# A change to a kernel

A Trainium2 kernel in Tile for eight cores. Each change is traced through the code before it is run; then its result is given, and at the end why.

## The inputs

From the reference program:

~~~python
D_MODEL = 2048
BATCH = 1
SEQ = 256
DEPTH = 1
SSD_WIDTH = D_MODEL
SSD_HEADDIM = 64
SSD_HEADS = SSD_WIDTH // SSD_HEADDIM
SSD_GROUPS = 4
SSD_STATE = 128
SSD_CONV_K = 3
SSD_CHUNK = 128
SC_WIDTH = D_MODEL
SC_GROUPS = 32
SC_CONV_K = 3
MIX_WIDTH = SSD_WIDTH + SC_WIDTH
XBC_WIDTH = SSD_WIDTH + 2 * SSD_GROUPS * SSD_STATE
IN_COLS = SSD_WIDTH + XBC_WIDTH + 2 * SSD_HEADS + 3 * SC_WIDTH
PEER_HEADS = 8
N_KEYS = 128
N_EXPERTS = N_KEYS * N_KEYS
PEER_TOPK = 16
D_QUERY = 512
PEER_TOKEN_BLOCK = 128
DEEPNORM_ALPHA = (2.0 * DEPTH) ** 0.25
DEEPNORM_BETA = (8.0 * DEPTH) ** -0.25
NORM_EPS = 1e-5
DT_MIN = 0.001
DT_MAX = 0.1
A_MIN = 1.0
A_MAX = 16.0
kernel_name = 'hymba_bissd_shortconv_peer_deepnorm_adaln'
_drawn_inputs = setup_float32
def setup_float32(seed: int = 0) -> dict:
    key = jax.random.key(0)
    ks = jax.random.split(key, 24)
    f32 = jnp.float32
    L = DEPTH
    def nrm(k, shape, std):
        return jax.random.normal(k, shape, f32) * std
    def dt_bias(k):
        dt = jnp.exp(jax.random.uniform(k, (L, SSD_HEADS), f32, math.log(DT_MIN), math.log(DT_MAX)))
        return dt + jnp.log(-jnp.expm1(-dt))
    return {
        'x': nrm(ks[0], (BATCH, SEQ, D_MODEL), 1.0),
        'c': nrm(ks[1], (BATCH, D_MODEL), 1.0),
        'w_ada': nrm(ks[2], (L, D_MODEL, 6 * D_MODEL), D_MODEL ** -0.5),
        'b_ada': nrm(ks[3], (L, 6 * D_MODEL), 0.01),
        'w_in': nrm(ks[4], (L, D_MODEL, IN_COLS), D_MODEL ** -0.5),
        'conv_ssd_w': nrm(ks[5], (L, SSD_CONV_K, XBC_WIDTH), SSD_CONV_K ** -0.5),
        'conv_ssd_b': nrm(ks[6], (L, XBC_WIDTH), 0.01),
        'dt_bias_f': dt_bias(ks[7]),
        'dt_bias_b': dt_bias(ks[8]),
        'a_log_f': jnp.log(jax.random.uniform(ks[9], (L, SSD_HEADS), f32, A_MIN, A_MAX)),
        'a_log_b': jnp.log(jax.random.uniform(ks[10], (L, SSD_HEADS), f32, A_MIN, A_MAX)),
        'd_skip': 1.0 + nrm(ks[11], (L, SSD_HEADS), 0.02),
        'ssd_norm_g': 1.0 + nrm(ks[12], (L, SSD_WIDTH), 0.02),
        'short_conv_w': nrm(ks[13], (L, SC_CONV_K, SC_WIDTH), SC_CONV_K ** -0.5),
        'sc_norm_g': 1.0 + nrm(ks[14], (L, SC_WIDTH), 0.02),
        'w_out': nrm(ks[15], (L, MIX_WIDTH, D_MODEL), DEEPNORM_BETA * MIX_WIDTH ** -0.5),
        'ln1_g': 1.0 + nrm(ks[16], (L, D_MODEL), 0.02),
        'ln1_b': nrm(ks[17], (L, D_MODEL), 0.01),
        'w_query': nrm(ks[18], (L, D_MODEL, PEER_HEADS * D_QUERY), D_MODEL ** -0.5),
        'sub_keys': nrm(ks[19], (L, PEER_HEADS, 2, N_KEYS, D_QUERY // 2), (D_QUERY // 2) ** -0.5),
        'expert_u': nrm(ks[20], (L, N_EXPERTS, D_MODEL), D_MODEL ** -0.5),
        'expert_v': nrm(ks[21], (L, N_EXPERTS, D_MODEL), DEEPNORM_BETA),
        'ln2_g': 1.0 + nrm(ks[22], (L, D_MODEL), 0.02),
        'ln2_b': nrm(ks[23], (L, D_MODEL), 0.01),
    }
def setup_float32(seed=0):
    import zlib
    import numpy as np
    out = dict(_drawn_inputs(seed))
    spreads = {}
    factors = {'conv_ssd_b': 6.164,
     'd_skip': 19.173,
     'ssd_norm_g': 3.68,
     'sc_norm_g': 3.991,
     'ln2_g': 7.794,
     'ln2_b': 16.216,
     'ln1_b': 2.725}
    for name, (base, spread) in spreads.items():
        noise = np.random.default_rng([zlib.crc32(name.encode()), seed]).standard_normal(out[name].shape)
        drawn = base * np.exp(spread * noise) if base else spread * noise
        out[name] = jnp.asarray(drawn.astype(out[name].dtype))
    for name, factor in factors.items():
        out[name] = (out[name] * factor).astype(out[name].dtype)
    return out
def setup_inputs():
    return {k: jnp.asarray(v).astype(jnp.bfloat16) for k, v in setup_float32(0).items()}
~~~

## The kernel

This version passes the check below. Parts that the changes do not touch are left out, as marked.

~~~python
import concourse.bass as bass
from concourse import mybir
from concourse.masks import make_identity
F32 = mybir.dt.float32
BF = mybir.dt.bfloat16
U32 = mybir.dt.uint32
ALU = mybir.AluOpType
ACT = mybir.ActivationFunctionType
AX = mybir.AxisListType
GROUPS = [list(range(8))]
NST = 7
ALPHA = 2.0 ** 0.25
# ... lines 13 to 24 left out
def _body(tc, ins, outs, dbg=None):
    nc = tc.nc
    V, S, G, T, SY = nc.vector, nc.scalar, nc.gpsimd, nc.tensor, nc.sync
    def dump(name, ap):
        if dbg and name in dbg:
            SY.dma_start(out=dbg[name][:], in_=ap)
    loads = []
    DEPTH = 3
    def after(i, j):
        tc.add_manual_dep(
            i.ins,
            j.ins.name,
            mybir.DependencyInfo(mybir.DependencyClass.Sync, mybir.DependencyReason.DATA),
            reason="bounded load queue",
        )
    def load(out, in_, gate=None):
# ... lines 41 to 47 left out
    def bc(ap, axis, shape):
        return ap.unsqueeze(axis).to_broadcast(shape)
    def gather(out_ap, in_ap, pattern, kind="repeat"):
        with tc.collective(replica_groups=GROUPS, shared_outs=[out_ap], sems=1) as cc:
            (recv,) = cc.sems
            inc = cc.remote_dma_broadcast_einops(out_ap, in_ap, remote_sem=recv, **{kind: pattern})
            cc.wait_inc(recv, inc, acquire=[out_ap])
    class Gathers:
        def __init__(self, *outs_):
            self.outs = outs_
        def __enter__(self):
            self.cm = tc.collective(replica_groups=GROUPS, shared_outs=list(self.outs), sems=len(self.outs))
            self.cc = self.cm.__enter__()
            self.incs = {}
            return self
        def send(self, n, in_ap, pattern, kind="repeat"):
            self.incs[n] = self.cc.remote_dma_broadcast_einops(self.outs[n], in_ap, remote_sem=self.cc.sems[n], **{kind: pattern})
        def __exit__(self, *exc):
            if exc[0] is None:
                for n in range(len(self.outs)):
                    self.cc.wait_inc(self.cc.sems[n], self.incs[n], acquire=[self.outs[n]])
            return self.cm.__exit__(*exc)
    from contextlib import ExitStack
    es = ExitStack()
    with es:
        pool = lambda n, b=1: es.enter_context(tc.sbuf_pool(name=n, bufs=b))
        cst = pool("cst")
# ... lines 75 to 77 left out
        ps = es.enter_context(tc.psum_pool(name="ps", bufs=1))
        eg = tc.sbuf_pool(name="early", bufs=2)
        tmp = eg.__enter__()
        def w8(name):
            return wp.tile([128, 16, 256], BF, name=name, tag="w8")
        def big(name, shape=(128, 8, 512)):
            return s8.tile(list(shape), BF, name=name, tag="s8")
        def mm(shape=(128, 512), dt=F32):
            return ps.tile(list(shape), dt, name="mm", tag="mm", bufs=4)
        def kload(t, src, gate=None):
            for h in range(2):
                g = gate[h] if isinstance(gate, tuple) else gate
                load(t[:, h * 8 : h * 8 + 8, :], src[h * 1024 : h * 1024 + 1024, :].rearrange("(k p) c -> p k c", p=128), g)
        def trp(shape, dt=BF):
            return ps.tile(list(shape), dt, name="tr", tag="tr", bufs=2)
        def sml(shape, dt=F32):
            return ps.tile(list(shape), dt, name="sm", tag="sm", bufs=2)
        crow = cst.tile([16, 128], BF, name="crow")
        SY.dma_start(out=crow[:], in_=ins["c"][0].rearrange("(k p) -> k p", p=128))
# ... lines 97 to 101 left out
        SY.dma_start(out=brow[:], in_=ins["b_ada"][0].rearrange("(m c) -> m c", m=6)[:, bass.ds(pid * 256, 256)])
        def ada(m, gate=None):
            t = w8(f"wa{m}")
            kload(t, ins["w_ada"][0][:, bass.ds(pid * 256 + m * 2048, 256)], gate)
            return t
        wa = {}
        for m in (1, 0):
            wa[m] = ada(m)
        load(x_sb[:, 1, :], ins["x"][0][128:256, :])
        idf = cst.tile([128, 128], F32, name="idf")
        make_identity(nc, idf[:])
        idb = cst.tile([128, 128], BF, name="idb")
        V.tensor_copy(idb[:], idf[:])
# ... lines 115 to 117 left out
        lrow = cst.tile([32, 256], BF, name="lrow")
        wdt = cst.tile([128, 16, 8], BF, name="wdt")
        cw, cb = ins["conv_ssd_w"][0], ins["conv_ssd_b"][0]
        own = bass.ds(pid * 256, 256)
        small = []
        def gl(out, in_):
            small.append(G.dma_start(out=out, in_=in_))
        for n, k in enumerate(("dt_bias_f", "dt_bias_b", "a_log_f", "a_log_b", "d_skip")):
            gl(rowt[:, 4 * n : 4 * n + 4], ins[k][:, bass.ds(pid * 4, 4)])
        SY.dma_start(out=vec[0:3, :], in_=cw[:, own])
        SY.dma_start(out=vec[3:4, :], in_=cb[own].unsqueeze(0))
        SY.dma_start(out=vec[9:12, 0:128], in_=cw[:, bass.ds(pid * 128 + 2048, 128)])
        SY.dma_start(out=vec[12:13, 0:128], in_=cb[bass.ds(pid * 128 + 2048, 128)].unsqueeze(0))
        SY.dma_start(out=vec[4:5, :], in_=ins["ssd_norm_g"][:, own])
        SY.dma_start(out=vec[5:8, :], in_=ins["short_conv_w"][0][:, own])
        SY.dma_start(out=vec[8:9, :], in_=ins["sc_norm_g"][:, own])
# ... lines 134 to 137 left out
        G.affine_select(out=mL, in_=mL, pattern=[[-1, 128]], compare_op=ALU.is_ge, fill=0.0, base=0, channel_multiplier=1)
        dm = cst.tile([128, 2, 128], BF, name="dm")
        V.tensor_scalar(dm[:], tri[:], -1.0, 1.0, ALU.mult, ALU.add)
        sel = cst.tile([24, 8], BF, name="sel")
        self_ = cst.tile([24, 8], F32, name="self_")
        V.tensor_tensor(self_[:], idf[0:24, 0:8], idf[0:24, 8:16], ALU.add)
        V.tensor_tensor(sel[:], self_[:], idf[0:24, 16:24], ALU.add)
        idbig = cst.tile([128, 128], BF, name="idbig")
        V.tensor_scalar(idbig[:], idf[:], 1.0e30, None, ALU.mult)
        onesb = cst.tile([128, 128], BF, name="onesb")
# ... lines 148 to 153 stand in the diff
        V.memset(blk[64:128, 64:128], 1.0)
        epsc = cst.tile([128, 3], F32, name="epsc")
        for n, e in enumerate((512 * EPS, 64 * EPS, EPS)):
            V.memset(epsc[:, n : n + 1], e)
        def rsqrt(out, in_, n):
            S.activation(out, in_, ACT.Ln, bias=epsc[:, n : n + 1])
            S.activation(out, out, ACT.Exp, scale=-0.5)
        E = mybir.EngineType
        es.enter_context(tc.manual_schedule(engines={E.PE, E.Activation, E.DVE}))
        pc = trp([128, 16])
        T.transpose(pc[:], crow[:], idb[0:16, 0:16])
# ... lines 165 to 168 left out
        S.activation(ce[:], ce[:], ACT.Exp, scale=-1.0)
        cd = cst.tile([128, 16], F32, name="cd")
        V.tensor_scalar(cd[:], ce[:], 1.0, None, ALU.add)
# ... lines 172 to 175 left out
        V.tensor_scalar(cn[:], cg[:], -1.0, 1.0, ALU.mult, ALU.add)
        V.tensor_tensor(ce[:], ce[:], cn[:], ALU.mult)
        V.tensor_tensor(ce[:], ce[:], cg[:], ALU.add)
# ... lines 179 to 182 left out
        V.tensor_tensor(sc2[:, :, 1], cs[:], sc2[:, :, 0], ALU.subtract)
        bT = cst.tile([128, 6, 2], F32, name="bT")
        pv = trp([128, 2, 6])
        for ct in range(2):
            T.transpose(pv[:, ct, :], brow[:, ct * 128 : ct * 128 + 128], idb[0:6, 0:6])
        V.tensor_copy(bT[:].rearrange("p m c -> p c m"), pv[:])
        def modcol(m, out):
            p = sml([128, 2, 2])
            for ct in range(2):
                for k in range(16):
                    T.matmul(p[:, ct, :], wa[m][:, k, ct * 128 : ct * 128 + 128], sc2[:, k, :], start=k == 0, stop=k == 15)
            t = cst.tile([128, 2], F32, name=f"modt{m}")
            V.tensor_reduce(t[:], p[:], AX.X, ALU.add)
            return V.scalar_tensor_tensor(out, t[:], 1.0 if m in (1, 4) else 0.0, bT[:, m, :], ALU.add, ALU.add)
        xT = big("xT", (128, 16, 256))
        def x_tr(t):
            for a8 in range(2):
                p = trp([128, 8, 128])
                for a in range(8):
                    T.transpose(p[:, a, :], x_sb[:, t, (a8 * 8 + a) * 128 : (a8 * 8 + a + 1) * 128], idb[:])
# ... lines 203 to 222 left out
        def win(name, pieces, gate=None):
# ... lines 224 to 233 left out
        for o, off in ((0, O_DT), (4, O_DT + 32)):
# ... lines 235 to 242 left out
        for a in range(16):
            R, ct = a // 2, a % 2
# ... lines 245 to 249 left out
        xown = cst.tile([128, 16, 32], F32, name="xown")
# ... lines 251 to 263 left out
        def proj(w, c0, n=128):
# ... lines 265 to 268 left out
        def silu(out, src, scale=1.0):
# ... lines 270 to 289 left out
        for ct in range(2):
# ... lines 291 to 323 left out
        wa[2] = ada(2)
        wo = []
        for half in range(2):
            t = w8(f"wo{half}")
            tv = t[:].rearrange("p a b -> p (a b)").rearrange("p (k d) -> p k d", k=4)
            for q in (1, 0):
                src = ins["w_out"][0][bass.ds(pid * 256 + q * 2048, 256), half * 1024 : half * 1024 + 1024]
# ... lines 331 to 393 left out
        pys = [ps.tile([128, 256], F32, name="py", tag="tr", bufs=2) for _ in range(2)]
# ... lines 395 to 412 left out
        def accum(h, d, mt):
            c, hh = h // 2, h % 2
            for k, (a, b, i, l) in enumerate(BLK[d]):
                T.matmul(
# ... lines 417 to 421 left out
                    skip_group_check=True,
# ... lines 423 to 426 left out
        for h in range(4):
            Ls = [decay(h, d) for d in range(2)]
            if h == 0:
                do_gc(0)
                pcb = mm((128, 2, 256))
                for i in range(2):
                    T.matmul(pcb[:, i, :], bcs[0][:, i * 128 : i * 128 + 128], bcs[1][:], start=True, stop=True)
                S.copy(cbm[:, 0, 0:256], pcb[:, 0, :])
                V.tensor_copy(cbm[:, 1, 128:384], pcb[:, 1, :])
                S.copy(cbm[:, 0, 256:384], pcb[:, 1, 128:256])
# ... lines 437 to 442 left out
            if h == 1:
                modcol(2, m3[:])
                gather(e3[:], m3[:], "R p f -> S p R f")
            if h % 2:
                c = h // 2
                yv = tmp.tile([128, 256], F32, name="yv")
                V.scalar_tensor_tensor(yv[:], xsf[:, c, :], dcol[:, c : c + 1], pys[c][:], ALU.mult, ALU.add)
                V.scalar_tensor_tensor(yg[:, c, :], yv[:], 0.5, sz[:, c, :], ALU.mult, ALU.mult)
                S.activation(ysq[:, c, :], yg[:, c, :], ACT.Square)
        S.preload_act_table_set("natural_log_exp_and_others")
        ev = lambda c: V.tensor_copy if c == "V" else S.copy
        ut, us_, utp = {}, {}, {}
        def u_load(ii, gate=None):
            us_[ii] = st.tile([128, 2048], BF, name="us", tag="st")
            load(us_[ii][:], ins["expert_u"][0][ii * 128 : ii * 128 + 128, :], gate)
        def u_trp(ii):
            utp[ii] = [trp([128, 8, 128]) for _ in range(2)]
            for hf in range(2):
                for a in range(8):
                    T.transpose(utp[ii][hf][:, a, :], us_[ii][:, (hf * 8 + a) * 128 : (hf * 8 + a + 1) * 128], idb[:])
        def u_ev(ii, engs):
            if ii % 2 == 0:
                ut[ii // 2] = wp.tile([128, 2, 16, 128], BF, name=f"ut{ii // 2}", tag="w8")
            for hf in range(2):
                ev(engs[hf])(ut[ii // 2][:, ii % 2, hf * 8 : hf * 8 + 8, :], utp[ii][hf][:])
        def u_tr(ii, engs):
            u_trp(ii)
            u_ev(ii, engs)
        def u_mm(ii):
            p = mm((128, 256))
            for a in range(16):
                T.matmul(p[:], ut[ii // 2][:, ii % 2, a, :], h2v(a), start=a == 0, stop=a == 15)
            S.activation(act[:, ii, :], p[:], ACT.Gelu)
        yn = tmp.tile([128, 4, 256], BF, name="yn", bufs=1)
        pss = sml([128, 2])
        for t in range(2):
            for c in range(2):
                T.matmul(pss[:, t : t + 1], ysq[:, c, t * 128 : t * 128 + 128], onesb[:, 0:1], start=c == 0, stop=c == 1)
        m2 = cst.tile([128, 2], F32, name="m2")
# ... lines 482 to 490 stand in the diff
        do_gb(1)
        kT = cst.tile([128, 4, 128], BF, name="kT")
        p = trp([128, 4, 128])
# ... lines 494 to 499 stand in the diff
        rsqrt(rs[:], ssp[:], 0)
        pq = mm((128, 512))
        for c in range(2):
            T.matmul(pq[:, c * 256 : c * 256 + 256], blk[:], sq[:, c, :], start=True, stop=True)
        rq = tmp.tile([128, 512], F32, name="rq", bufs=1)
        rsqrt(rq[:], pq[:], 1)
        u_trp(0)
        prs = mm((128, 256))
        for t in range(2):
            T.matmul(prs[:, t * 128 : t * 128 + 128], rs[:, t : t + 1].to_broadcast([128, 128]), idf[:], start=True, stop=True)
        for c in range(2):
# ... lines 511 to 664 stand in the diff
        rt = tmp.tile([16, 8, 3, 32], BF, name="rt", bufs=1)
        resbs = []
        ges = []
        def topk(tt):
            sc = scs[tt]
            tv = tmp.tile([128, 2, 16], F32, name="tv")
            ti = tmp.tile([128, 2, 16], U32, name="ti")
            for o in (0, 8):
                for j in range(2):
                    V.max(tv[:, j, o : o + 8], sc[:, j, :])
# ... lines 675 to 684 left out
            cand = tmp.tile([128, 16, 16], F32, name="cand")
            V.tensor_tensor(cand[:], bc(tv[:, 0, :], 2, [128, 16, 16]), bc(tv[:, 1, :], 1, [128, 16, 16]), ALU.add)
            yield
            cf = cand[:].rearrange("p a b -> p (a b)")
# ... lines 689 to 699 left out
            ges.append((sv, nm))
# ... lines 701 to 711 left out
            res = tmp.tile([128, 2, 16], F32, name="res")
            for j in range(2):
                V.tensor_tensor(eq[:, j], bc(abf[:, j, :], 1, [128, 16, 16]), io32[:, 0:16, 0:16], ALU.is_equal)
            yield
            V.tensor_tensor(eq[:], eq[:], bc(tif[:], 3, [128, 2, 16, 16]), ALU.mult)
            yield
            V.tensor_reduce(res[:], eq[:].rearrange("p j n k -> p j k n"), AX.X, ALU.add)
            resb = tmp.tile([128, 3, 16], BF, name="resb")
            resbs.append(resb)
# ... lines 721 to 739 stand in the diff
                ge = tmp.tile([128, 16], F32, name="ge")
# ... lines 741 to 759 stand in the diff
        def onehots(t8):
            o1 = tmp.tile([128, 128, 8], BF, name="o1")
            o2 = tmp.tile([128, 128, 8], BF, name="o2")
            row = lambda n: bc(rr[:, 32 * n + t8 * 8 : 32 * n + t8 * 8 + 8], 1, [128, 128, 8])
            i = V.tensor_tensor(o2[:], io32[:, :, 0:8], row(1), ALU.is_equal)
            V.tensor_tensor(o1[:], io32[:, :, 0:8], row(0), ALU.is_equal)
# ... lines 766 to 772 stand in the diff
            for t4 in range(2):
                t0 = t8 * 8 + t4 * 4
                p = mm((128, 4, 128))
                for n in range(4):
                    T.matmul(p[:, n, :], o2[:, :, t4 * 4 + n], o1[:, :, t4 * 4 + n], start=True, stop=True)
                S.copy(gs_[:, :, :, t0 : t0 + 4], p[:].rearrange("p n (s i) -> p s i n", s=8))
            if t8 == 3:
                gr = big("grecv", (128, 8, 16, 32))
# ... lines 781 to 794 stand in the diff
                        gate_g = i
                    nx += 1
        gated(15)
        dump("W", act[:])
# ... lines 799 to 890 stand in the diff
~~~

## The check

Each version is built for the chip and then run in the instruction-level simulator with its race detector on. The run must end, and the outputs must be finite and agree with the reference within bounds. A version can fail by a data race, a semaphore race, a deadlock, NaN or inf, wrong values, a read of memory that it has not written, or a refusal by the build. The simulator fills memory that was never written with NaN and refuses most reads of bytes that still belong to an earlier tile. Tile gives a tile its slot at its first write; tiles of one tag take their slots in the order in which the code first writes them, while other ready work may be reordered; a deadlock over slots is found when the kernel is built.

## Change 1, to the kernel above

~~~diff
--- before.py
+++ after.py
@@ -148,6 +148,8 @@
         V.memset(onesb[:], 1.0)
         onesm = cst.tile([128, 128], BF, name="onesm")
         V.memset(onesm[:], 1.0 / 2048)
+        onesn = cst.tile([128, 1], BF, name="onesn")
+        V.memset(onesn[:], -1.0 / 2048)
         blk = cst.tile([128, 128], BF, name="blk")
         V.memset(blk[:], 0.0)
         V.memset(blk[0:64, 0:64], 1.0)
@@ -482,9 +484,14 @@
         gate2 = V.tensor_copy(m2[:], pss[:])
         u_load(0)
         u_load(1)
-        wa[4] = ada(4, gate2)
-        wa[3] = ada(3)
-        for ii in range(2, 5):
+        wa[4] = ada(4)
+        wa[3] = ada(3, gate2)
+        wq = []
+        def wq_load(j, gate=None):
+            wq.append(w8(f"wq{j}"))
+            kload(wq[j], ins["w_query"][0][:, j * 256 : j * 256 + 256], gate)
+        wq_load(0)
+        for ii in range(2, 4):
             u_load(ii)
         e2 = cst.tile([128, 8, 2], F32, name="e2")
         gather(e2[:], m2[:], "R p f -> S p R f")
@@ -494,6 +501,11 @@
         for n in range(4):
             T.transpose(p[:, n, :], key[:, n // 2, (n % 2) * 128 : (n % 2) * 128 + 128], idb[:])
         V.tensor_copy(kT[:], p[:])
+        lT = cst.tile([128, 4, 16], F32, name="lT")
+        ln = lambda n: lT[:, n, :]
+        pl = sml([128, 2, 32], BF)
+        for ct in range(2):
+            T.transpose(pl[:, ct, :], lrow[:, ct * 128 : ct * 128 + 128], idb[0:32, 0:32])
         ssp = cst.tile([128, 2], F32, name="ssp")
         V.tensor_reduce(ssp[:], e2[:, bass.ds(grp * 2, 2), :].rearrange("p r t -> p t r"), AX.X, ALU.add)
         rs = cst.tile([128, 2], F32, name="rs")
@@ -511,154 +523,138 @@
             V.scalar_tensor_tensor(yn[:, c, :], yg[:, c, :], gsc[:, 0, c : c + 1], prs[:], ALU.mult, ALU.mult)
         for c in range(2):
             V.scalar_tensor_tensor(yn[:, 2 + c, :], ysc[:, c, :], gsc[:, 1, c : c + 1], rq[:, c * 256 : c * 256 + 256], ALU.mult, ALU.mult)
+        for ct in range(2):
+            V.tensor_copy(lT[:].rearrange("p n (r c) -> p c (n r)", c=2)[:, ct], pl[:, ct, :])
+        ga = cst.tile([128, 32], F32, name="ga")
+        V.tensor_scalar(ga[:].rearrange("p (n a) -> p n a", n=2), lT[:, 0:2, :], ALPHA, None, ALU.mult)
         u_ev(0, "VS")
         dump("yn", yn[:])
         m4 = cst.tile([128, 2, 2], F32, name="m4")
         e4 = cst.tile([128, 8, 4], F32, name="e4")
-        sm_ = big("smix", (128, 2, 8, 8, 32))
+        sm_ = big("smix", (128, 2, 8, 16, 16))
         rm = big("rmix", (128, 2, 8, 256))
         wops = {}
-        def wo_mm(a, ks):
-            if a not in wops:
-                wops[a] = mm((128, 256))
+        def wo_mm(h, a, ks):
+            if (h, a) not in wops:
+                wops[h, a] = mm((128, 128))
             for k in ks:
-                T.matmul(wops[a][:], wo[a // 8][:, k, (a % 8) * 128 : (a % 8) * 128 + 128], yn[:, k, :], start=k == 0, stop=k == 3)
-        def wo_out(a):
-            p = wops[a]
+                y = yn[:, k, :].rearrange("p (s h t) -> p h s t", s=8, h=2)[:, h]
+                T.matmul(wops[h, a][:], wo[a // 8][:, k, (a % 8) * 128 : (a % 8) * 128 + 128], y, start=k == 0, stop=k == 3)
+        def wo_out(h, a):
             g1c = e3[:, a // 2, a % 2 : a % 2 + 1]
-            o = sm_[:, a // 8, :, a % 8, :]
-            pv_ = p[:].rearrange("p (s t) -> p s t", s=8)
+            o = sm_[:, h, :, a, :]
+            pv_ = wops[h, a][:].rearrange("p (s t) -> p s t", s=8)
             if a % 2:
                 return V.tensor_scalar(o, pv_, g1c, None, ALU.mult)
             return S.activation(o, pv_, ACT.Copy, scale=g1c)
+        modcol(4, m4[:, 0, :])
         for a in range(3):
-            wo_mm(a, (0, 1))
-        with Gathers(rm[:, 0], e4[:], rm[:, 1]) as gx:
+            wo_mm(0, a, (0, 1))
+        with Gathers(rm[:, 0], e4[:]) as gx:
             for a in range(16):
-                wo_mm(a, (2, 3) if a < 3 else (0, 1, 2, 3))
-                gate3 = wo_out(a)
+                wo_mm(0, a, (2, 3) if a < 3 else (0, 1, 2, 3))
+                gate_a = wo_out(0, a)
                 if a == 7:
-                    gx.send(0, sm_[:, 0].rearrange("p s a t -> p s (a t)"), "R p S f -> S p R f", "rearrange")
-                    u_load(5, gate3)
-                    for n, m in enumerate((4, 3)):
-                        modcol(m, m4[:, n, :])
+                    modcol(3, m4[:, 1, :])
                     gx.send(1, m4[:].rearrange("p a b -> p (a b)"), "R p f -> S p R f")
-            gx.send(2, sm_[:, 1].rearrange("p s a t -> p s (a t)"), "R p S f -> S p R f", "rearrange")
-        wq = []
-        for j in range(2):
-            wq.append(w8(f"wq{j}"))
-            kload(wq[j], ins["w_query"][0][:, j * 256 : j * 256 + 256], gate3)
-        u_load(6)
+            gx.send(0, sm_[:, 0].rearrange("p s a t -> p s (a t)"), "R p S f -> S p R f", "rearrange")
+        wq_load(1, gate_a)
         eg.__exit__(None, None, None)
         tmp = es.enter_context(tc.sbuf_pool(name="late", bufs=2, reuse_waits="tile"))
         io32 = tmp.tile([128, 128, 16], BF, name="io32", tag="io32", bufs=1)
         G.iota(io32[:], pattern=[[1, 128], [0, 16]], base=0, channel_multiplier=0, allow_small_or_imprecise_dtypes=True)
-        class Norm:
-            def __init__(self, name, res):
-                self.res = res
-                self.v = tmp.tile([128, 16, 32], F32, name=name + "v", tag="lnv", bufs=1)
-                self.vb = tmp.tile([128, 16, 64], BF, name=name + "vb", tag="lnvb", bufs=2)
-                self.p = sml([128, 64])
-                self.mu = tmp.tile([128, 32], F32, name=name + "mu", tag="lnmu", bufs=1)
-                self.r = tmp.tile([128, 32], F32, name=name + "r", tag="lnr", bufs=1)
-            def put(self, src, a0, a1):
-                s = slice(a0, a1)
-                V.tensor_tensor(self.v[:, s], self.res[:, s], src, ALU.add)
-                S.activation(self.vb[:, s, 32:64], self.v[:, s], ACT.Square)
-                V.tensor_copy(self.vb[:, s, 0:32], self.v[:, s])
-            def stat(self, chunks, first, last):
-                for a in chunks:
-                    T.matmul(self.p[:], onesm[:], self.vb[:, a, :], start=first, stop=last and a == chunks[-1])
-                    first = False
-            def add(self, src, a0, a1):
-                self.put(src, a0, a1)
-                self.stat(range(a0, a1), a0 == 0, a1 == 16)
-            def stats(self):
-                p, mu, r = self.p, self.mu, self.r
-                V.tensor_copy(mu[:], p[:, 0:32])
-                V.tensor_tensor(r[:], mu[:], mu[:], ALU.mult)
-                V.tensor_tensor(r[:], p[:, 32:64], r[:], ALU.subtract)
-                rsqrt(r[:], r[:], 2)
-                return mu, r
-            def done(self):
-                v = self.v
-                mu, r = self.stats()
-                V.tensor_tensor(v[:], v[:], bc(mu[:], 1, [128, 16, 32]), ALU.subtract)
-                V.tensor_tensor(v[:], v[:], bc(r[:], 1, [128, 16, 32]), ALU.mult)
-                return v
-        act = big("act", (128, 16, 256))
-        lT = cst.tile([128, 4, 16], F32, name="lT")
-        ln = lambda n: lT[:, n, :]
         v16 = lambda ap: ap.rearrange("p (r c) -> p r c", c=2)
         mod4 = lambda n: e4[:, :, 2 * n : 2 * n + 2]
         g2_ = cst.tile([128, 16], F32, name="g2_")
         b2_ = cst.tile([128, 16], F32, name="b2_")
-        ga = cst.tile([128, 32], F32, name="ga")
-        pl = trp([128, 2, 32])
-        for ct in range(2):
-            T.transpose(pl[:, ct, :], lrow[:, ct * 128 : ct * 128 + 128], idb[0:32, 0:32])
-        for ct in range(2):
-            V.tensor_copy(lT[:].rearrange("p n (r c) -> p c (n r)", c=2)[:, ct], pl[:, ct, :])
-        V.tensor_scalar(ga[:].rearrange("p (n a) -> p n a", n=2), lT[:, 0:2, :], ALPHA, None, ALU.mult)
-        n1 = Norm("l1", xown[:])
-        for half in range(2):
-            psum8 = mm((128, 256))
+        act = big("act", (128, 16, 256))
+        v1 = tmp.tile([128, 2, 16, 16], F32, name="l1v", tag="lnv", bufs=1)
+        vb1 = tmp.tile([128, 2, 16, 32], BF, name="l1vb", tag="lnvb", bufs=2)
+        mr1 = tmp.tile([128, 2, 2, 16], F32, name="l1mr", bufs=1)
+        hm = tmp.tile([128, 2, 16, 16], BF, name="hm", bufs=1)
+        h2 = big("h2", (128, 16, 256))
+        h2h = lambda h: h2[:, 8 * h : 8 * h + 8, :]
+        h2v = lambda a: h2[:, :, a * 16 : a * 16 + 16]
+        B16 = [128, 16, 16]
+        psums, pst1 = {}, {}
+        def ln1_sum(h):
+            psums[h] = mm((128, 256))
             for R in range(8):
-                T.matmul(psum8[:], idb[:], rm[:, half, R, :], start=R == 0, stop=R == 7)
-            n1.add(psum8[:].rearrange("p (a t) -> p a t", a=8), half * 8, half * 8 + 8)
-            if half == 0:
-                u_tr(1, "VS")
-        V.tensor_tensor(v16(g2_[:]), v16(ln(0)), mod4(0), ALU.mult)
-        V.tensor_tensor(v16(b2_[:]), v16(ln(1)), mod4(0), ALU.mult)
-        V.tensor_tensor(v16(b2_[:]), v16(b2_[:]), mod4(1), ALU.add)
-        mu, r = n1.stats()
-        u_tr(2, "SS")
+                T.matmul(psums[h][:], idb[:], rm[:, h, R, :], start=R == 0, stop=R == 7)
+        def ln1_put(h):
+            V.tensor_tensor(v1[:, h], xown[:, :, h * 16 : h * 16 + 16], psums[h][:].rearrange("p (a t) -> p a t", a=16), ALU.add)
+            S.activation(vb1[:, h, :, 16:32], v1[:, h], ACT.Square)
+            V.tensor_copy(vb1[:, h, :, 0:16], v1[:, h])
+        def ln1_stat(h):
+            pst1[h] = sml([128, 32])
+            for a in range(16):
+                T.matmul(pst1[h][:], onesm[:], vb1[:, h, a, :], start=a == 0, stop=a == 15)
+        def ln1_out(h):
+            p, mu, r = pst1[h], mr1[:, h, 0, :], mr1[:, h, 1, :]
+            V.tensor_copy(mu, p[:, 0:16])
+            V.tensor_tensor(r, mu, mu, ALU.mult)
+            V.tensor_tensor(r, p[:, 16:32], r, ALU.subtract)
+            rsqrt(r, r, 2)
+            ht = tmp.tile(B16, F32, name="ht", tag="cand")
+            V.tensor_tensor(v1[:, h], v1[:, h], bc(mu, 1, B16), ALU.subtract)
+            V.tensor_tensor(ht[:], v1[:, h], bc(g2_[:], 2, B16), ALU.mult)
+            V.tensor_tensor(ht[:], ht[:], bc(r, 1, B16), ALU.mult)
+            i = V.tensor_tensor(hm[:, h], ht[:], bc(b2_[:], 2, B16), ALU.add)
+            gather(h2h(h), hm[:, h].rearrange("p a t -> p (a t)"), "R p f -> S p R f")
+            return i
+        for a in range(16):
+            wo_mm(1, a, (0, 1, 2, 3))
+            gate_b = wo_out(1, a)
+            if a == 11:
+                ln1_sum(0)
+            if a == 13:
+                ln1_put(0)
+                V.tensor_tensor(v16(g2_[:]), v16(ln(0)), mod4(0), ALU.mult)
+                V.tensor_tensor(v16(b2_[:]), v16(ln(1)), mod4(0), ALU.mult)
+                V.tensor_tensor(v16(b2_[:]), v16(b2_[:]), mod4(1), ALU.add)
+        gather(rm[:, 1], sm_[:, 1].rearrange("p s a t -> p s (a t)"), "R p S f -> S p R f", "rearrange")
+        u_load(4, gate_b)
+        ln1_stat(0)
+        u_tr(1, "SS")
+        gate_h = ln1_out(0)
+        u_load(5, gate_h)
+        u_load(6)
+        u_trp(2)
+        ln1_sum(1)
+        ln1_put(1)
+        u_ev(2, "SS")
+        ln1_stat(1)
         u_tr(3, "SS")
-        hm = tmp.tile([128, 16, 32], BF, name="hm", tag="hm", bufs=1)
-        ht = tmp.tile([128, 512], F32, name="ht", tag="scT", bufs=1)[:].rearrange("p (a t) -> p a t", a=16)
-        h2 = big("h2")
-        h2h = h2[:].rearrange("p r f -> p (r f)").rearrange("p (h r f) -> p h r f", h=2, r=8)
-        h2v = lambda a: h2h[:, a // 8, :, (a % 8) * 32 : (a % 8) * 32 + 32]
-        nv = n1.v[:]
-        V.tensor_tensor(nv, nv, bc(mu[:], 1, [128, 16, 32]), ALU.subtract)
-        with Gathers(h2h[:, 0], h2h[:, 1]) as gx:
-            for half in range(2):
-                s = slice(half * 8, half * 8 + 8)
-                V.tensor_tensor(nv[:, s], nv[:, s], bc(r[:], 1, [128, 8, 32]), ALU.mult)
-                V.tensor_tensor(ht[:, s], nv[:, s], bc(g2_[:, s], 2, [128, 8, 32]), ALU.mult)
-                gate4 = V.tensor_tensor(hm[:, s], ht[:, s], bc(b2_[:, s], 2, [128, 8, 32]), ALU.add)
-                gx.send(half, hm[:, s].rearrange("p a t -> p (a t)"), "R p f -> S p R f")
-        dump("hm", hm[:])
-        for ii in range(4, NST):
-            u_tr(ii, "SV")
+        gate4 = ln1_out(1)
         for ii in range(NST, 2 * NST):
             u_load(ii, gate4 if ii == NST else None)
-        x1a = tmp.tile([128, 16, 32], F32, name="x1a", bufs=1)
-        V.tensor_tensor(x1a[:], nv, bc(ga[:, 0:16], 2, [128, 16, 32]), ALU.mult)
-        V.tensor_tensor(x1a[:], x1a[:], bc(ga[:, 16:32], 2, [128, 16, 32]), ALU.add)
+        x1a = tmp.tile([128, 2, 16, 16], F32, name="x1a", bufs=1)
+        def residual():
+            for h in range(2):
+                V.tensor_tensor(x1a[:, h], v1[:, h], bc(mr1[:, h, 1, :], 1, B16), ALU.mult)
+                V.tensor_tensor(x1a[:, h], x1a[:, h], bc(ga[:, 0:16], 2, B16), ALU.mult)
+                V.tensor_tensor(x1a[:, h], x1a[:, h], bc(ga[:, 16:32], 2, B16), ALU.add)
         qh = tmp.tile([128, 4, 256], BF, name="qh", bufs=1)
         ql = tmp.tile([128, 4, 256], BF, name="ql", bufs=1)
         scT = tmp.tile([128, 512], F32, name="scT", tag="scT", bufs=1)[:].rearrange("p (j t) -> p j t", j=2)
-        def score(j):
-            p = mm((128, 256))
+        scs = []
+        cols = lambda h: slice(h * 128, h * 128 + 128)
+        def query(h, i):
+            p = mm((128, 128))
+            for a in range(16):
+                T.matmul(p[:], wq[i // 2][:, a, (i % 2) * 128 : (i % 2) * 128 + 128], h2h(h)[:, :, a * 16 : a * 16 + 16], start=a == 0, stop=a == 15)
+            S.copy(qh[:, i, cols(h)], p[:])
+            V.tensor_tensor(ql[:, i, cols(h)], p[:], qh[:, i, cols(h)], ALU.subtract)
+        def score(h, j):
+            p = mm((128, 128))
             for n in range(4):
                 i = 2 * j + n % 2
-                T.matmul(p[:], kT[:, i, :], (ql if n // 2 else qh)[:, i, :], start=n == 0, stop=n == 3)
-            (V.tensor_copy if j else S.copy)(scT[:, j, :], p[:])
-        for i in range(4):
-            p = mm((128, 256))
-            for a in range(16):
-                T.matmul(p[:], wq[i // 2][:, a, (i % 2) * 128 : (i % 2) * 128 + 128], h2v(a), start=a == 0, stop=a == 15)
-            S.copy(qh[:, i, :], p[:])
-            V.tensor_tensor(ql[:, i, :], p[:], qh[:, i, :], ALU.subtract)
-            if i == 2:
-                score(0)
-        score(1)
-        scs = []
-        for tt in range(2):
+                T.matmul(p[:], kT[:, i, :], (ql if n // 2 else qh)[:, i, cols(h)], start=n == 0, stop=n == 3)
+            S.copy(scT[:, j, cols(h)], p[:])
+        def scores(h):
             p = mm((128, 256))
             for j in range(2):
-                T.transpose(p[:, j * 128 : j * 128 + 128], scT[:, j, tt : 256 : 2], idf[:])
+                T.transpose(p[:, j * 128 : j * 128 + 128], scT[:, j, cols(h)], idf[:])
             sc = tmp.tile([128, 2, 128], F32, name="sc")
             S.copy(sc[:], p[:].rearrange("p (j k) -> p j k", j=2))
             scs.append(sc)
@@ -721,19 +717,41 @@
             yield
             V.tensor_copy(resb[:, 0:2, :], res[:])
             yield
-        for _ in zip(topk(0), topk(1)):
-            pass
+        def adv(g, n):
+            for _ in range(n):
+                next(g, None)
+        for i in range(4):
+            query(0, i)
+            if i == 2:
+                score(0, 0)
+        u_tr(4, "SS")
+        score(0, 1)
+        scores(0)
+        tk0 = topk(0)
+        u_tr(5, "SS")
+        for i in range(4):
+            query(1, i)
+            if i == 2:
+                score(1, 0)
+            adv(tk0, 2)
+        u_tr(6, "SS")
+        score(1, 1)
+        scores(1)
+        adv(tk0, 4)
+        tk1 = topk(1)
+        for _ in range(20):
+            adv(tk0, 1)
+            adv(tk1, 1)
         def unit(n, between=None):
             k = n + NST
             if k < 16:
-                u_tr(k, "SS" if k < 11 else "VS")
+                u_tr(k, "SS" if k < 10 else "VS")
                 if k + NST < 16:
                     u_load(k + NST)
             if between:
                 between()
             u_mm(n)
-        for ii in range(3):
-            unit(ii)
+        unit(0)
         def weights():
             for tt in range(2):
                 sv, nm = ges[tt]
@@ -741,19 +759,19 @@
                 S.activation(ge[:], sv[:], ACT.Exp, bias=nm[:, 0:1], accum_out=nm[:, 1:2])
                 V.reciprocal(nm[:, 1:2], nm[:, 1:2])
                 V.tensor_scalar(resbs[tt][:, 2, :], ge[:], nm[:, 1:2], None, ALU.mult)
-        unit(3, weights)
-        unit(4)
+        unit(1, weights)
+        unit(2)
         for tt in range(2):
             p = sml([16, 3, 128], BF)
             for n in range(3):
                 T.transpose(p[:, n, :], resbs[tt][:, n, :], idb[:])
-            V.tensor_copy(rt[:, :, :, tt : 32 : 2], p[:].rearrange("k n (s q) -> k n s q", s=8).rearrange("k n s q -> k s n q"))
+            V.tensor_copy(rt[:, :, :, tt * 16 : tt * 16 + 16], p[:].rearrange("k n (s q) -> k s n q", s=8))
         rr = tmp.tile([128, 96], BF, name="rr", bufs=1)
         gather(rr[:], rt[:].rearrange("k s n t -> k s (n t)"), "R k S f -> S (R k) f", "rearrange")
         wa[5] = ada(5)
         m5 = cst.tile([128, 2], F32, name="m5")
         e5 = cst.tile([128, 8, 2], F32, name="e5")
-        unit(5, lambda: modcol(5, m5[:]))
+        unit(3, lambda: modcol(5, m5[:]))
         gather(e5[:], m5[:], "R p f -> S p R f")
         gs_ = big("gsend", (128, 8, 16, 32))
         os_ = {}
@@ -766,7 +784,7 @@
             V.tensor_tensor(o1[:], o1[:], row(2), ALU.mult)
             os_[t8] = o1, o2
             return i
-        unit(6)
+        unit(4)
         gate_v = onehots(0)
         for t8 in range(4):
             o1, o2 = os_[t8]
@@ -781,14 +799,15 @@
                 gather(gr[:].rearrange("p r i t -> p r (i t)"), gs_[:].rearrange("p s i t -> p s (i t)"), "R p S f -> S p R f", "rearrange")
             else:
                 onehots(t8 + 1)
-            unit(7 + t8)
+            unit(5 + t8)
+        residual()
         def gated(ii):
-            o = act[:, ii, :].rearrange("p (r t) -> p r t", r=8)
-            return V.tensor_tensor(o, o, gr[:, :, ii, :], ALU.mult)
+            o = act[:, ii, :].rearrange("p (h r t) -> p h r t", h=2, r=8)
+            return V.tensor_tensor(o, o, gr[:, :, ii, :].rearrange("p r (h t) -> p h r t", h=2), ALU.mult)
         nx = 0
-        for ii in range(11, 16):
+        for ii in range(9, 16):
             unit(ii)
-            if ii >= 13:
+            if ii >= 12:
                 while nx < ii:
                     i = gated(nx)
                     if nx == 0:
@@ -799,92 +818,144 @@
         S.preload_act_table_set("natural_log_exp_and_others")
         fs = big("fs", (128, 4, 1024))
         fr = big("fr", (128, 4, 1024))
-        gbB = tmp.tile([128, 2, 512], BF, name="gbB", tag="io32", bufs=1)
+        gbB = tmp.tile([128, 2, 256], BF, name="gbB", tag="io32", bufs=1)
         gB, bB = gbB[:, 0], gbB[:, 1]
-        v2 = tmp.tile([128, 16, 32], F32, name="l2v", tag="lnv", bufs=1)
-        vbs = {}
-        vg = tmp.tile([128, 512], F32, name="vg", tag="scT", bufs=1)[:].rearrange("p (b a t) -> p b a t", b=4, a=4)
-        blocks = (0, 2, 4, 6, 1, 3, 5, 7)
-        pieces = ((0, 1), (2, 3), (4, 5), (6,), (7,))
-        view = lambda b, n: b[:, n // 2].rearrange("p (s f) -> p s f", s=8) if n < 6 else b[:, 3, (n - 6) * 512 : (n - 5) * 512].rearrange("p (s f) -> p s f", s=8)
-        pmu, pms = sml([128, 1]), sml([128, 1])
-        def collect(q):
-            blks = pieces[q]
-            w = 64 * len(blks)
-            p9 = mm((128, w))
-            for R in range(8):
-                T.matmul(p9[:], idb[:], view(fr, blks[0])[:, R, :], start=R == 0, stop=R == 7)
-            vb = vbs[q] = tmp.tile([128, 2, 2, 2, 4, 32], BF, name="l2vb", tag="lnvb", bufs=2)
-            for k, n in enumerate(blks):
-                v = blocks[n]
-                s = slice(2 * v, 2 * v + 2)
-                rp = bc(v2[:, s], 2, [128, 2, 4, 32])
-                V.tensor_tensor(v2[:, s], x1a[:, s], p9[:, k * 64 : k * 64 + 64].rearrange("p (a t) -> p a t", a=2), ALU.add)
-                S.activation(vb[:, k, 1], rp, ACT.Square)
-                V.tensor_copy(vb[:, k, 0], rp)
-            for n in blks:
-                v = blocks[n]
-                V.tensor_tensor(vg[:, 2 * (v % 2) : 2 * (v % 2) + 2, v // 2, :], v2[:, 2 * v : 2 * v + 2], bc(ln(2)[:, 2 * v : 2 * v + 2], 2, [128, 2, 32]), ALU.mult)
-        def collect_stat(q):
-            for k, n in enumerate(pieces[q]):
-                for o, pp in ((0, pmu), (1, pms)):
-                    for x in range(2):
-                        T.matmul(pp[:], vbs[q][:, k, o, x].rearrange("p a t -> p (a t)"), onesm[:, 0:1], start=n == 0 and x == 0, stop=n == 7 and x == 1)
-        pT = trp([128, 4, 128], F32)
-        def turn(b):
-            T.transpose(pT[:, b, :], vg[:, b].rearrange("p a t -> p (a t)"), idf[:])
-        for n, vch in enumerate(blocks):
-            vt = w8(f"vt{vch}")
-            kload(vt, ins["expert_v"][0][:, vch * 256 : vch * 256 + 256], {0: gate_v, 4: gate_g}.get(n))
-            if n == 6:
-                for t, k in ((gB, "ln2_g"), (bB, "ln2_b")):
-                    for a in range(4):
-                        SY.dma_start(out=t[a * 32 : a * 32 + 32, :], in_=ins[k][:, a * 512 : a * 512 + 512].to_broadcast([32, 512]))
+        v2 = tmp.tile([128, 2, 16, 16], F32, name="l2v", tag="lnv", bufs=1)
+        vg = tmp.tile([128, 512], F32, name="vg", tag="scT", bufs=1)[:].rearrange("p (h b a t) -> p h b a t", h=2, b=2, a=8)
+        vt = {}
+        for n in range(8):
+            vt[n] = w8(f"vt{n}")
+            kload(vt[n], ins["expert_v"][0][:, n * 256 : n * 256 + 256], {0: gate_v, 4: gate_g}.get(n))
+        for t, k in ((gB, "ln2_g"), (bB, "ln2_b")):
+            for a in range(8):
+                SY.dma_start(out=t[a * 16 : a * 16 + 16, :], in_=ins[k][:, a * 256 : a * 256 + 256].to_broadcast([16, 256]))
+        class Piece:
+            def __init__(self, tile, off, blks, hs):
+                self.blks, self.hs = blks, hs
+                self.X, self.H = 2 * len(blks), len(hs)
+                w = self.H * self.X * 16
+                self.w = w
+                self.src = fs[:, tile, off : off + 8 * w].rearrange("p (s f) -> p s f", s=8)
+                self.dst = fr[:, tile, off : off + 8 * w].rearrange("p (s f) -> p s f", s=8)
+                self.vb = {}
+            def put(self, n, dd, p):
+                x = 2 * self.blks.index(n) + dd
+                o = self.src.rearrange("p s (h x t) -> p s h x t", h=self.H, t=16)[:, :, :, x, :]
+                if self.H == 1:
+                    o = o[:, :, 0, :]
+                    i = p[:].rearrange("p (s t) -> p s t", s=8)
+                else:
+                    o = o.rearrange("p s h t -> p h s t")
+                    i = p[:].rearrange("p (h s t) -> p h s t", h=2, s=8)
+                a = 2 * n + dd
+                gc_ = e5[:, a // 2, a % 2 : a % 2 + 1]
+                if dd:
+                    V.tensor_scalar(o, i, gc_, None, ALU.mult)
+                else:
+                    S.activation(o, i, ACT.Copy, scale=gc_)
+            def collect(self):
+                X, H, h0, a0, v0 = self.X, self.H, self.hs[0], 2 * self.blks[0], self.blks[0]
+                p9 = mm((128, self.w))
+                for R in range(8):
+                    T.matmul(p9[:], idb[:], self.dst[:, R, :], start=R == 0, stop=R == 7)
+                V.tensor_tensor(v2[:, h0 : h0 + H, a0 : a0 + X, :], x1a[:, h0 : h0 + H, a0 : a0 + X, :], p9[:].rearrange("p (h x t) -> p h x t", h=H, x=X), ALU.add)
+                for h in self.hs:
+                    vb = self.vb[h] = tmp.tile([128, X, 2, 8, 16], BF, name="l2vb", tag="lnvb", bufs=2)
+                    v = v2[:, h, a0 : a0 + X, :]
+                    rp = bc(v, 2, [128, X, 8, 16])
+                    S.activation(vb[:, :, 1], rp, ACT.Square)
+                    V.tensor_copy(vb[:, :, 0], rp)
+                for h in self.hs:
+                    v = v2[:, h, a0 : a0 + X, :].rearrange("p (a b) t -> p a b t", b=2)
+                    g = ln(2)[:, a0 : a0 + X].rearrange("p (a b) -> p a b", b=2).unsqueeze(3).to_broadcast([128, X // 2, 2, 16])
+                    V.tensor_tensor(vg[:, h, :, v0 : v0 + X // 2, :].rearrange("p b a t -> p a b t"), v, g, ALU.mult)
+            def stat(self):
+                for h in self.hs:
+                    for x in range(self.X):
+                        for k in range(2):
+                            T.matmul(
+                                pst[:, 2 * h + k : 2 * h + k + 1],
+                                self.vb[h][:, x, k].rearrange("p a t -> p (a t)"),
+                                onesm[:, 0:1] if k else onesn[:],
+                                start=self.blks[0] == 0 and h == 0 and x == 0 and k == 0,
+                                stop=self.blks[-1] == 7 and x == self.X - 1,
+                                skip_group_check=True,
+                            )
+        pst = sml([128, 4])
+        pa0, pa1 = Piece(0, 0, (0, 1), (0, 1)), Piece(1, 0, (2, 3), (0, 1))
+        pb0, pb1 = Piece(2, 0, (4, 5), (0,)), Piece(2, 512, (6, 7), (0,))
+        pc0, pc1, pc2 = Piece(3, 0, (4, 5), (1,)), Piece(3, 512, (6,), (1,)), Piece(3, 768, (7,), (1,))
+        def vblock(n, piece):
             for dd in range(2):
-                a = vch * 2 + dd
-                p = mm((128, 256))
+                p = mm((128, 128 * piece.H))
+                c0 = 128 * piece.hs[0]
                 for ii in range(16):
-                    T.matmul(p[:], vt[:, ii, dd * 128 : dd * 128 + 128], act[:, ii, :], start=ii == 0, stop=ii == 15)
-                gc_ = e5[:, a // 2, a % 2 : a % 2 + 1]
-                x = ((n % 2) * 2 if n < 6 else 0) + dd
-                o = view(fs, n)[:, :, x * 32 : x * 32 + 32]
-                pv_ = p[:].rearrange("p (s t) -> p s t", s=8)
-                if a % 2:
-                    V.tensor_scalar(o, pv_, gc_, None, ALU.mult)
-                else:
-                    S.activation(o, pv_, ACT.Copy, scale=gc_)
-            if n % 2 == 1 or n == 6:
-                gather(view(fr, n), view(fs, n), "R p S f -> S p R f", "rearrange")
-            for at, q in ((3, 0), (5, 1), (6, 2), (7, 3)):
-                if n == at:
-                    collect(q)
-            for at, q in ((4, 0), (6, 1), (7, 2)):
-                if n == at:
-                    collect_stat(q)
-        collect_stat(3)
-        for b in range(2):
-            turn(b)
-        collect(4)
-        collect_stat(4)
-        for b in range(2, 4):
-            turn(b)
-        mr = tmp.tile([128, 4], F32, name="mr", bufs=1)
-        mu, r, nmr = mr[:, 0:1], mr[:, 1:2], mr[:, 2:3]
-        V.tensor_copy(mu, pmu[:])
-        V.tensor_tensor(r, mu, mu, ALU.mult)
-        V.tensor_tensor(r, pms[:], r, ALU.subtract)
-        rsqrt(r, r, 2)
-        V.scalar_tensor_tensor(nmr, mu, -1.0, r, ALU.mult, ALU.mult)
-        oa = big("oall")
-        ov = outs[0][0].rearrange("(r t) (a f) -> a t r f", r=8, a=4)
-        om = tmp.tile([128, 512], BF, name="om", bufs=1)
-        ub = tmp.tile([128, 512], F32, name="ub", tag="cand", bufs=2)
-        with Gathers(*[oa[:, :, hb * 256 : hb * 256 + 256] for hb in range(2)]) as gx:
-            for hb in range(2):
-                s = slice(hb * 256, hb * 256 + 256)
-                V.scalar_tensor_tensor(ub[:, s], gB[:, s], nmr, bB[:, s], ALU.mult, ALU.add)
-                V.scalar_tensor_tensor(om[:, s], pT[:, 2 * hb : 2 * hb + 2, :].rearrange("p b d -> p (b d)"), r, ub[:, s], ALU.mult, ALU.add)
-                gx.send(hb, om[:, s], "R p f -> S p R f")
-        for hb in range(2):
-            for a in range(4):
-                (SY if a % 2 else S).dma_start(out=ov[a][:, :, hb * 256 : hb * 256 + 256], in_=oa[a * 32 : a * 32 + 32, :, hb * 256 : hb * 256 + 256])
+                    T.matmul(p[:], vt[n][:, ii, dd * 128 : dd * 128 + 128], act[:, ii, c0 : c0 + 128 * piece.H], start=ii == 0, stop=ii == 15)
+                piece.put(n, dd, p)
+        def send(piece):
+            gather(piece.dst, piece.src, "R p S f -> S p R f", "rearrange")
+        oa = big("oall", (128, 2, 8, 256))
+        ov = outs[0][0].rearrange("(r h t) (a f) -> h a t r f", r=8, h=2, a=8)
+        om = tmp.tile([128, 2, 256], BF, name="om", bufs=1)
+        pTs = {}
+        def turn(h):
+            pTs[h] = trp([128, 2, 128], F32)
+            for b in range(2):
+                T.transpose(pTs[h][:, b, :], vg[:, h, b].rearrange("p a t -> p (a t)"), idf[:])
+        def ln2_out(h):
+            mr = tmp.tile([128, 4], F32, name="mr")
+            r = mr[:, 2:3]
+            V.tensor_copy(mr[:, 0:2], pst[:, 2 * h : 2 * h + 2])
+            V.scalar_tensor_tensor(r, mr[:, 0:1], mr[:, 0:1], mr[:, 1:2], ALU.mult, ALU.subtract)
+            S.activation(r, r, ACT.Ln, bias=epsc[:, 2:3], scale=-1.0)
+            S.activation(r, r, ACT.Exp, scale=-0.5)
+            tb = tmp.tile([128, 256], F32, name="tb", tag="cand")
+            V.scalar_tensor_tensor(tb[:], gB, mr[:, 0:1], pTs[h][:].rearrange("p b d -> p (b d)"), ALU.mult, ALU.add)
+            V.scalar_tensor_tensor(om[:, h], tb[:], r, bB, ALU.mult, ALU.add)
+        def store(h, engines, gate=None):
+            for a in range(8):
+                i = engines[a % len(engines)].dma_start(out=ov[h][a], in_=oa[a * 16 : a * 16 + 16, h])
+                if gate is not None:
+                    after(i, gate)
+        vblock(0, pa0)
+        vblock(1, pa0)
+        send(pa0)
+        vblock(2, pa1)
+        pa0.collect()
+        vblock(3, pa1)
+        send(pa1)
+        pa0.stat()
+        vblock(4, pb0)
+        pa1.collect()
+        vblock(5, pb0)
+        send(pb0)
+        pa1.stat()
+        vblock(6, pb1)
+        vblock(7, pb1)
+        send(pb1)
+        pb0.collect()
+        vblock(4, pc0)
+        pb0.stat()
+        pb1.collect()
+        vblock(5, pc0)
+        pb1.stat()
+        turn(0)
+        with Gathers(pc0.dst, oa[:, 0], pc1.dst) as gx:
+            gx.send(0, pc0.src, "R p S f -> S p R f", "rearrange")
+            ln2_out(0)
+            gx.send(1, om[:, 0], "R p f -> S p R f")
+            vblock(6, pc1)
+            gx.send(2, pc1.src, "R p S f -> S p R f", "rearrange")
+        vblock(7, pc2)
+        send(pc2)
+        pc0.collect()
+        pc0.stat()
+        pc1.collect()
+        pc1.stat()
+        pc2.collect()
+        pc2.stat()
+        turn(1)
+        store(0, [SY])
+        ln2_out(1)
+        gather(oa[:, 1], om[:, 1], "R p f -> S p R f")
+        store(1, [SY, S])
~~~

### Trace

1. Hunks in order.
   - Hunk 1: a bf16 column `onesn` of -1/2048.
   - Hunk 2: `wa[4]` loses its gate, `wa[3]` gains it; `wq_load(0)` is early (tag w8); `u_load` runs 2 to 3.
   - Hunk 3: `lT` and `pl` move up; `pl` goes from tag tr to tag sm.
   - Hunk 4: `ga` moves up; output projection, exchange, LN1, query and scores are split into token halves `h`; `eg.__exit__` now sits before the second `wo_mm` loop.
   - Hunk 5: top-k is stepped by `adv` between queries; `unit` is renumbered.
   - Hunks 6 to 9: `rt` layout, unit indices, `gated` view, `residual()`.
   - Hunk 10: tail rewritten with `Piece`, `pst`, `turn`, `ln2_out`, `store`.

2. Hunk 1. `onesn` is memset on V before any use, and 1/2048 is exact in bf16. It serves k=0 in `stat`, so column 2h of `pst` holds minus the mean.

3. Tag w8. Are there enough slots for an earlier `wq0`? When `ut0` is written, the live tiles are `wo0`, `wo1`, `wa4`, `wa3`, `wq0` and `ut0`: six. The old order already held `ut0..ut3` with `wq0` and `wq1`: six. The matmuls of `modcol(4)` and `modcol(3)` do not depend on `wq1`. Later, vt4..vt7 are used twice; vt0 and vt1 free early. No cycle appears.

4. Tag sm, two slots. The order is `pss`, `pl`, modcol(4), modcol(3), `pst1[0]`, `pst1[1]`, two result transposes, modcol(5), `pst`. The V copies of `pl` stand before the modcol(3) write that reuses its slot. `pl` is bf16, as its transposes' input is. `lT` is filled by both `ct` copies before `ga` reads it. Closed.

5. Projection shapes. `yn[:, k, :].rearrange("p (s h t) -> p h s t", s=8, h=2)[:, h]` gives [128,8,16], 128 moving columns into [128,128]. `sm_[:, h, :, a, :]` is [128,8,16]; `sm_[:, 0]` flattens to [128,8,256], matching `rm[:, 0]`. At most three `wops` are open before the loop, and each later one follows a `wo_out`, so four mm slots suffice.

6. Does `yn` outlive its pool? It comes from `tmp` of pool `early`; `eg.__exit__` and the `late` pool stand before `wo_mm(1, a, (0, 1, 2, 3))`, which still reads `yn`. `late` tiles such as `io32` and `v1` may take the same bytes. A tile's release depends on all of its accessors and is generated from the traced accesses, and `late` is opened with `reuse_waits="tile"`. On that basis a writer over `yn`'s bytes waits for the matmuls of a=15 also. The printed lines do not show how an exited pool treats a later read, so this stays the weakest place.

7. If that wait exists, does it lock? The first V write to `late` is `ln1_put(0)` at a=13. Should `v1` overlap `yn`, V waits for PE to finish a=14 and a=15. PE then needs mm slots: `psums[0]` holds one, `wops[1,12]` was drained by S and `wops[1,13]` by V before `ln1_put`. Two free slots take a=14 and a=15, so `yn` is released and V goes on. The iota on G does not sit ahead of anything these matmuls need. No deadlock.

8. LN1. `v1[:, h]` is [128,16,16] from `xown[:, :, h*16:h*16+16]` plus `psums[h]`. `vb1` keeps values in 0:16 and squares in 16:32, and the `pst1` columns match. `ln1_out` scales by `g2_` and `r`, adds `b2_`, and sends `hm` into `h2[:, 8h:8h+8]`. `g2_` and `b2_` are formed at a=13, after the e4 gather. `v1` keeps v minus the mean, so `residual` multiplies by `r` and `ga` correctly, and it runs before `v2` takes tag lnv.

9. Token order. `h2v(a)` is `h2[:, :, a*16:a*16+16]`, columns (h, R, t). `scores(h)` transposes columns of one half, so row R*16+t. `rt[..., tt*16:tt*16+16]` splits (s q) with q=16, giving core-local token h*16+t. `gated` reads `gr` as (h t) against `act` as (h r t). These agree.

10. Does `adv` exhaust both generators? tk0 gets 8+4+20 = 32 steps, tk1 20. The printed yields are few; other yields are in left-out lines, so the total cannot be formed. Overshoot is harmless through `next(g, None)`. tk0 leads, so `ges` and `resbs` append in order 0, 1.

11. Tag s8. At the first write of `oa`, `act`, `fs` and `fr` are live: four with it. The old code held `h2`, `act`, `gs_` and `gr` at once, also four. For `h2` the neighbours are `smix` and `rmix`. Fits.

12. Piece sizes. pa: w = 2*4*16 = 128, 8w = 1024. pb: w = 64, 512 at offsets 0 and 512. pc0 512, pc1 256 at 512, pc2 256 at 768. Each piece writes every x and both `dd` before its send. Tag lnvb, two slots of 2 KiB: pa0 takes both, pa0.stat precedes pa1.collect, and pb0.stat precedes pb1.collect.

13. `pst` holds four interleaved sums in one bank. Start is set only at pa0, h=0, x=0, k=0. By the Trainium skill's PSUM page, first_mm clears the bank's bits, and a matmul without it overwrites where the bit is clear and adds afterwards. So columns 1 to 3 start fresh and later pieces accumulate. `ln2_out(0)` reads columns 0:2 after pb1.stat; Tile serializes its same-bank reads with pc0.stat.

14. `ln2_out`: r = mean² minus mean square, then Ln with scale -1 and eps, Exp at -0.5. `tb` = g·(-mean) + v·g; `om` = tb·r + b. Only one tensor input is in PSUM. Partition a*16+t matches `gbB`'s rows, `vg`'s (a t) and `ov[h][a]`. The store reads `oa[:, 0]` after its acquire.

15. Weighed: no printed line yields a certain fault. The riskiest access is the read of `yn` after `eg.__exit__`, closed by the all-accessor release with `reuse_waits="tile"`; next is the unseen yield count. The forecast is that the version passes, with a refused or stale read of `yn` as the main alternative.

Verdict before the run: it passes the check (chance of passing: 64 in 100).

### Result

The version passed the check.

## Why change 1 passed

A near version deadlocked:

~~~text
concourse.bass_interp.DeadlockException: Deadlock detected!
Tile tr_959 (needed by I-968, InstMatmult from kernel.py::464) is waiting for a slot of tag 'tr' (without tag= or offset=, a tile's tag is its name) of pool 'ps' (bufs=2); all of that tag's slots are held by tr_944, tr_958.
If the tiles on a line above must be live at the same time, raise bufs= for their tag or give some of them another tag.
Core 0, ins I-969, InstMatmult from kernel.py::464 deadlocked waiting for instruction I-968, InstMatmult from kernel.py::464 to start in instruction I-969
[cut]
~~~

From that version to this one:

~~~diff
--- before.py
+++ after.py
@@ -504,5 +504,5 @@
         lT = cst.tile([128, 4, 16], F32, name="lT")
         ln = lambda n: lT[:, n, :]
-        pl = trp([128, 2, 32])
+        pl = sml([128, 2, 32], BF)
         for ct in range(2):
             T.transpose(pl[:, ct, :], lrow[:, ct * 128 : ct * 128 + 128], idb[0:32, 0:32])
~~~

The risky place is the moved `lT` transpose. PE, Activation and DVE run in the written order under `tc.manual_schedule`. PE writes `pl`, later does `u_trp(0)`, and only then the `prs` matmuls. DVE copies `pl` into `lT` only after the `yn` operations that read `prs[:]`. So `pl` stays live across `u_trp(0)`, which needs two tiles of tag `tr`, and `trp` has `bufs=2`.

The near version had `pl = trp([128, 2, 32])`. Its message shows tr_959 waiting while tr_944 and tr_958 hold both slots; these are likely `utp[0][1]`, `pl` and `utp[0][0]`, since the message prints no variable names. The cycle is: the second `u_trp(0)` tile needs `pl` released, the `lT` copies follow `yn`, `yn` needs `prs`, and `prs` follows `u_trp(0)` on PE.

`pl = sml([128, 2, 32], BF)` takes `pl` out of that tag. `kT`'s tile is copied out before, so `u_trp(0)` gets both `tr` slots. In `sm`, `pss` is released by the `m2` copy, modcol(4) can take its slot, and modcol(3) comes after the `lT` copies. In the kernel before the change the copies followed the `pl` transposes at once, with no `u_trp` between. The rule, that a slot waits for its holder's release, comes from the message and the code.

On a chip. No chip run of this version is shown, and a pass in the simulator leaves that open.

The trace in hindsight. Step 4 decided the point that matters: it placed `pl` in the two-slot `sm` order and put the `lT` copies before modcol(3). Recounted against the diff, step 1 misnumbers its hunks: the diff has nine, so the `rt`, unit, `gated` and `residual()` edits are hunks 6 to 8 and the tail is hunk 9, not 10. Nothing later rests on that count. The trace noted in step 1 that `pl` left tag `tr`, but never asked what `u_trp(0)` would meet had it stayed, so the cycle that the near run shows was not reached. It ranked the read of `yn` after `eg.__exit__` as the riskiest access; the pass settles that doubt for the simulator. Step 3's fit in w8 rests on a left-out `bufs`, and step 10's yield total on left-out lines; both end well in the run.

To carry over. When a PSUM transpose is moved earlier but its copy-out stays behind operations that need later matmuls, count the tag's slots that PE must take in between, in written order per engine.
